# A change to a kernel

A Trainium2 kernel in raw Bass. Each change is traced through the code before it is run; then its result is given, and at the end why.

## The inputs

From the reference program:

~~~python
D_MODEL = 1024
BATCH = 1
SEQ = 256
DEPTH = 2
N_MIXERS = 4
RMS_EPS = 1e-6
LN_EPS = 1e-5
MLA_HEADS = 16
MLA_Q_RANK = 384
MLA_KV_RANK = 256
MLA_NOPE = 64
MLA_ROPE = 32
MLA_V = 64
ROPE_BASE = 10000.0
Q_BLOCK = 128
LRU_WIDTH = D_MODEL
LRU_HEADS = 8
LRU_HEAD_DIM = LRU_WIDTH // LRU_HEADS
CONV_WIDTH = 4
LRU_C = 8.0
POOL_WINDOWS = (2, 4, 8, 16)
POOL_GROUP = D_MODEL // len(POOL_WINDOWS)
GMLP_WIDTH = D_MODEL
GMLP_GROUPS = 4
GMLP_GROUP_DIM = GMLP_WIDTH // GMLP_GROUPS
GMLP_CHUNK = 128
D_FF = 3584
N_EXPERTS = 8
TOP_K = 2
MOE_BLOCK = 256
kernel_name = "hybrid_interleaved_mla_rglru_pool_gmlp_moe"
~~~

The reference program's inputs, by name, type and shape:

~~~text
x: float32 [1, 256, 1024]
positions: int32 [1, 256]
norm_mix: float32 [2, 1024]
norm_ffn: float32 [2, 1024]
norm_final: float32 [1024]
mla_w_in: float32 [1, 1024, 672]
mla_q_norm: float32 [1, 384]
mla_kv_norm: float32 [1, 256]
mla_w_uq: float32 [1, 384, 1536]
mla_w_ukv: float32 [1, 256, 2048]
mla_w_o: float32 [1, 1024, 1024]
lru_w_in: float32 [1, 1024, 2048]
lru_conv_w: float32 [1, 4, 1024]
lru_conv_b: float32 [1, 1024]
lru_w_a: float32 [1, 8, 128, 128]
lru_b_a: float32 [1, 1024]
lru_w_x: float32 [1, 8, 128, 128]
lru_b_x: float32 [1, 1024]
lru_lam: float32 [1, 1024]
lru_w_out: float32 [1, 1024, 1024]
pool_w_grp: float32 [0, 4, 256, 256]
pool_scale: float32 [0, 1024]
gmlp_w_in: float32 [0, 1024, 2048]
gmlp_ln_g: float32 [0, 1024]
gmlp_ln_b: float32 [0, 1024]
gmlp_w_s: float32 [0, 4, 128, 128]
gmlp_b_s: float32 [0, 4, 128]
gmlp_w_out: float32 [0, 1024, 1024]
ffn_w_gate: float32 [1, 1024, 3584]
ffn_w_up: float32 [1, 1024, 3584]
ffn_w_down: float32 [1, 3584, 1024]
moe_w_router: float32 [1, 1024, 8]
moe_w_gate: float32 [1, 8, 1024, 3584]
moe_w_up: float32 [1, 8, 1024, 3584]
moe_w_down: float32 [1, 8, 3584, 1024]
~~~

## The kernel

This version passes the check below. Parts that the changes do not touch are left out, as marked.

~~~python
from contextlib import ExitStack
import numpy as np
import concourse.bass as bass
from concourse import mybir
F32 = mybir.dt.float32
F32R = mybir.dt.float32r
BF16 = mybir.dt.bfloat16
I32 = mybir.dt.int32
ALU = mybir.AluOpType
ACT = mybir.ActivationFunctionType
AX = mybir.AxisListType.X
P = 128
BANK = 512
# ... lines 14 to 16 left out
def trunk(nc, x, positions, norm_mix, norm_ffn, norm_final, mla_w_in, mla_q_norm, mla_kv_norm,
# ... lines 18 to 20 left out
    T, D = x.shape[1], x.shape[2]
    TT, KT = T // P, D // P
# ... lines 23 to 30 left out
    F = ffn_w_gate.shape[2]
    E = moe_w_router.shape[2]
    STEPS = F // BANK
    SLOT_TOKENS = P
    SLOTS = 6
    UNIT = 2048
    CONV = lru_conv_w.shape[1]
    assert T == 256 and D == 1024 and F % BANK == 0 and LAT == 672
    with ExitStack() as ctx:
        def sb(stack, name, shape, dt):
            return stack.enter_context(nc.sbuf_tensor(name, shape, dt))
        def sem(name):
            return ctx.enter_context(nc.semaphore(name))
# ... lines 44 to 46 left out
        res = sb(ctx, "res", [P, TT, D], F32)
# ... lines 48 to 54 left out
        rstd = sb(ctx, "rstd", [P, 4], F32)
# ... lines 56 to 58 left out
        psum = ctx.enter_context(nc.psum_tensor("psum", [P, 8, BANK], F32))
        with ExitStack() as s:
            gain_mla = sb(s, "gain_mla", [P, D], F32)
            xn_mla = sb(s, "xn_mla", [P, TT, D], F32)
# ... lines 63 to 67 left out
        with ExitStack() as s:
            gain_ffn = sb(s, "gain_ffn", [P, D], F32)
            xn_ffn = sb(s, "xn_ffn", [P, TT, D], F32)
            xTh_ffn = sb(s, "xTh_ffn", [P, KT, T], F32R)
            xTl_ffn = sb(s, "xTl_ffn", [P, KT, T], F32R)
            hid_f = sb(s, "hid_f", [P, TT, BANK], F32)
            hTh_f = sb(s, "hTh_f", [P, TT, 4, P], F32R)
            hTl_f = sb(s, "hTl_f", [P, TT, 4, P], F32R)
        with ExitStack() as s:
            gain_lru = sb(s, "gain_lru", [P, 2 * D], F32)
            xn_lru = sb(s, "xn_lru", [P, TT, D], F32)
# ... lines 79 to 85 left out
            sp_t = sb(s, "sp_t", [P, 8, KT], F32)
        with ExitStack() as s:
            xTh_moe = sb(s, "xTh_moe", [P, KT, T], F32R)
            xTl_moe = sb(s, "xTl_moe", [P, KT, T], F32R)
            xn_hi = sb(s, "xn_hi", [P, TT, D], F32R)
            hid_m = sb(s, "hid_m", [P, BANK], F32)
# ... lines 92 to 95 left out
            before = sb(s, "before", [P, P], F32)
# ... lines 97 to 99 left out
            wr = sb(s, "wr", [P, KT, E], F32)
            wr_hi = sb(s, "wr_hi", [P, KT, E], F32R)
            wr_lo = sb(s, "wr_lo", [P, KT, E], F32R)
            rt = sb(s, "rt", [P, 8, TT, E], F32)
# ... lines 104 to 109 stand in the diff
            with ExitStack() as s2:
# ... lines 111 to 117 stand in the diff
        rows = k[:, 0].rearrange("p h c -> p (h c)")[:, 0:P]
        angle_area = q[:, 1].rearrange("p h c -> p (h c)")
        pos_area = q[0:TT, 0].rearrange("p h c -> p (h c)")
        pos_f, pos_i = pos_area[:, 0:P], pos_area[:, P:2 * P].bitcast(I32)
        turns = angle_area[:, 0:2 * TT * HALF].rearrange("p (n t c) -> p n t c", n=2, t=TT)
        red = angle_area[:, P:P + 2 * TT * HALF].rearrange("p (n t c) -> p n t c", n=2, t=TT)
        rope_area = res[:, 1, LAT:LAT + HEADS * HALF].rearrange("p (h c) -> p h c", c=HALF)
        qkT = gain_mla.rearrange("p (b n) -> p b n", b=2)
        v = xn_mla
        probs = res[:, 0, 0:6 * P].rearrange("p (b n) -> p b n", b=2)
        probs_T = res[:, 1, 0:6 * P].rearrange("p (b n) -> p b n", b=2)
        att = res[:, 0, 6 * P:8 * P].rearrange("p (a b) -> p a b", b=32)
# ... lines 130 to 132 left out
        decay = gain_lru.rearrange("p (c t) -> p c t", t=T)
        drive = x_br[:, :, CONV - 1:]
        CB, BA, LAM = 32, 40, 56
        states = xn_lru.rearrange("p a (c t) -> p (a c) t", t=T)
# ... lines 137 to 139 left out
        landed = [sem(f"landed{n}") for n in range(SLOTS)]
        hi_done = [sem(f"hi_done{n}") for n in range(SLOTS)]
        lo_done = [sem(f"lo_done{n}") for n in range(SLOTS)]
        used = [sem(f"used{n}") for n in range(SLOTS)]
        FFN_BASE = 2
        LRU_BASE = FFN_BASE + STEPS
        MOE_BASE = [LRU_BASE + (13 - s + SLOTS - 1) // SLOTS for s in range(SLOTS)]
        def mla_use(n):
            return n % SLOTS, n // SLOTS + 1
        def lru_use(n):
            return n % SLOTS, LRU_BASE + n // SLOTS + 1
        x_in = [sem(f"x_in{t}") for t in range(TT)]
        x_again = sem("x_again")
# ... lines 153 to 160 stand in the diff
        mult_in = sem("mult_in")
        mult_ready = sem("mult_ready")
        small_in = sem("small_in")
        gain_in = [sem(f"gain_in{n}") for n in range(6)]
# ... lines 165 to 167 left out
        xn_ready = sem("xn_ready")
# ... lines 169 to 197 left out
        o_hi = sem("o_hi")
        o_lo = sem("o_lo")
        heads_over = sem("heads_over")
# ... lines 201 to 206 stand in the diff
        fT_ps = sem("fT_ps")
        fT_hi = sem("fT_hi")
        fT_lo = sem("fT_lo")
        pads = sem("pads")
        sp_exp = sem("sp_exp")
        sp_in = sem("sp_in")
# ... lines 213 to 228 left out
        out_ps = sem("out_ps")
# ... lines 230 to 257 left out
        out_ready = sem("out_ready")
# ... lines 259 to 263 left out
        W_IN, W_UQ, W_UKV, W_O = 0, 3, 6, 8
# ... lines 265 to 270 left out
        L_X, L_AX, L_G, L_OUT = 0, 4, 5, 9
# ... lines 272 to 275 left out
        ffn_v = [ffn_w_gate.rearrange("e (h k p) (j f) -> e h j p k f", h=2, p=P, f=BANK),
# ... lines 277 to 283 left out
        def load(sp, use, src):
            s, n = use
            if not isinstance(n, int) or n > 1:
                sp.wait_ge(lo_done[s], n - 1)
            a, b = src.shape[1], src.shape[2]
            dst = raw[:, s, 0:a * b].rearrange("p (a b) -> p a b", b=b)
            sp.dma_start(dst, src).then_inc(landed[s], 16)
        def split_hi(act, use, width=UNIT):
            s, n = use
            act.wait_ge(landed[s], n * 16)
            if not isinstance(n, int) or n > 1:
                act.wait_ge(used[s], n - 1)
            act.activation(w_hi[:, s, 0:width], raw[:, s, 0:width], ACT.Copy).then_inc(hi_done[s], 1)
        def split_lo(eng, use, width=UNIT):
            s, n = use
            eng.wait_ge(hi_done[s], n)
            eng.tensor_tensor(w_lo[:, s, 0:width], raw[:, s, 0:width], w_hi[:, s, 0:width].bitcast(F32),
                              ALU.subtract).then_inc(lo_done[s], 1)
# ... lines 302 to 314 left out
        def transpose_tokens(pe, phase, src):
            for t in range(TT):
                pe.wait_ge(xn_ready, TT * phase + t + 1)
# ... lines 318 to 323 left out
        def xT_high(act, phase, dst):
            for t in range(TT):
                for h in range(2):
                    act.wait_ge(xT_ps, 4 * phase + 2 * t + h + 1)
# ... lines 328 to 330 left out
        def xT_low(dve, phase, dst, high):
            for t in range(TT):
                for h in range(2):
                    dve.wait_ge(xT_hi, 4 * phase + 2 * t + h + 1)
                    area = (slice(None), slice(4 * h, 4 * h + 4), slice(t * P, (t + 1) * P))
                    dve.tensor_tensor(dst[area], psum[:, 2 * t + h].rearrange("p (a b) -> p a b", b=P),
                                      high[area].bitcast(F32), ALU.subtract).then_inc(xT_lo, 1)
        block = ctx.enter_context(nc.Block())
        @block.sync
        def _(sp):
            for t in range(TT):
# ... lines 342 to 350 stand in the diff
                s, c = lru_use(n)
                if n != L_AX:
                    load(sp, (s, c), lru_units[n])
                    continue
                sp.wait_ge(lo_done[s], c - 1)
                half = UNIT // 2
                sp.dma_start(raw[:, s, 0:half].rearrange("p (h j) -> p h j", j=P),
                             lru_w_a[0].rearrange("h i j -> i h j")).then_inc(landed[s], 16)
                sp.dma_start(raw[:, s, half:UNIT].rearrange("p (h j) -> p h j", j=P),
                             lru_w_x[0].rearrange("h i j -> i h j")).then_inc(wx_landed, 16)
            def moe_loads(e, j, step):
                for s in range(SLOTS):
                    load(sp, (s, step + (MOE_BASE[s] + 1)), moe_v[s // 2][e, s % 2, j])
            with sp.Fori(0, E) as e:
                with sp.Fori(0, STEPS) as j:
                    moe_loads(e, j, e * STEPS + j)
            sp.wait_ge(plan_ready, 1)
            n_pass = sp.value_load(n_pass_i[0:1, 0:1], min_val=1, max_val=2)
            with sp.If(n_pass > 1):
                with sp.Fori(0, E) as e:
                    with sp.Fori(0, STEPS) as j:
                        moe_loads(e, j, e * STEPS + j + E * STEPS)
            for t in range(TT):
                sp.wait_ge(out_ready, t + 1)
                sp.dma_start(out[0, t * P:(t + 1) * P, :], xn_out[:, t, :]).then_inc(stored, 16)
            sp.wait_ge(stored, 16 * TT)
        @block.gpsimd
        def _(pool):
            links = [0]
            def link(ins):
                links[0] += 1
                ins.then_inc(pool_link, 1)
                pool.wait_ge(pool_link, links[0])
            def gain(n, dst, src):
                pool.dma_start(dst, src.partition_broadcast(P)).then_inc(gain_in[n], 16)
            gain(0, gain_mla[:], norm_mix[0])
            for n, w in enumerate([lru_conv_w[0].rearrange("w (c p) -> (w c) p", p=P)]
                                  + [a[0].rearrange("(c p) -> c p", p=P)
                                     for a in (lru_conv_b, lru_b_a, lru_b_x, lru_lam)]):
                at = 0 if n == 0 else 24 + 8 * n
                pool.dma_start(rows[at:at + w.shape[0], :], w).then_inc(small_in, 16)
# ... lines 392 to 394 left out
            pool.affine_select(out=ident[:], in_=ident[:], compare_op=ALU.not_equal, fill=1.0, base=0,
                               pattern=[[-1, P]], channel_multiplier=1).then_inc(const, 1)
            pool.affine_select(out=mask[:, P:2 * P], in_=mask[:, P:2 * P], compare_op=ALU.is_ge,
# ... lines 398 to 411 stand in the diff
            pool.dma_start(gain_mla[:, 0:QR], mla_q_norm[0].partition_broadcast(P)).then_inc(gain_in[1], 16)
            pool.dma_start(gain_mla[:, QR:QR + KVR], mla_kv_norm[0].partition_broadcast(P)).then_inc(gain_lat, 16)
            for n in range(W_UQ, W_UKV):
                split_lo(pool, mla_use(n), UQ)
            pool.wait_ge(trig_ready, 1)
            def rope(t, src, dst, width, areas):
                sin = trig[:, 0, t].unsqueeze(1).broadcast_to([P, width, HALF])
                cos = trig[:, 1, t].unsqueeze(1).broadcast_to([P, width, HALF])
# ... lines 420 to 425 left out
                link(pool.tensor_tensor(dst[:, :, 0:HALF], a, b, ALU.subtract))
                link(pool.tensor_tensor(a, x2, cos, ALU.mult))
                link(pool.tensor_tensor(dst[:, :, HALF:ROPE], a, c, ALU.add))
            def areas(t, width):
# ... lines 430 to 437 stand in the diff
            for t in range(TT):
                pool.wait_ge(q_copied, 3 * (t + 1))
                qr = q[:, t, :, NOPE:QK]
                rope(t, qr, qr, HEADS, areas(t, HEADS))
                pool.tensor_copy(k[:, t, :, NOPE:QK],
                                 latent[:, t, QR + KVR:LAT].unsqueeze(1).broadcast_to([P, HEADS, ROPE])
# ... lines 444 to 463 stand in the diff
            pool.wait_ge(moe_const, 2)
            pool.affine_select(out=before[:], in_=before[:], compare_op=ALU.is_gt, fill=0.0, base=0,
                               pattern=[[1, P]], channel_multiplier=-1).then_inc(moe_const, 1)
            pool.iota(slot_no[:], pattern=[[1, SLOT_TOKENS]], base=0, channel_multiplier=0,
                      allow_small_or_imprecise_dtypes=True).then_inc(moe_const, 1)
# ... lines 469 to 475 stand in the diff
                return s, step + (MOE_BASE[s] + 1)
            with pool.Fori(0, n_pass) as p:
                with pool.Fori(0, E * STEPS - 1) as j:
                    split_lo(pool, pool_use(5, p * (E * STEPS) + j))
                    split_lo(pool, pool_use(1, p * (E * STEPS) + j + 1))
# ... lines 481 to 489 stand in the diff
                return act.activation(dst, src, ACT.Copy)
            for n in range(W_IN, W_UQ):
                split_hi(act, mla_use(n), IN_TILES[n][1] * LAT)
            xT_high(act, 0, xTh_mla)
            for n in range(W_UQ, W_UKV):
                split_hi(act, mla_use(n), UQ)
            act.wait_ge(angles, 1)
            act.activation(trig[:], red[:], ACT.Sin).then_inc(trig_ready, 1)
            for t in range(TT):
                for b, (c0, c1) in enumerate([(0, BANK), (BANK, LAT)]):
                    if t == TT - 1 and b == 1:
                        act.wait_ge(used[mla_use(W_UQ - 1)[0]], 1)
# ... lines 502 to 504 left out
            for n in range(W_UKV, W_O):
                split_hi(act, mla_use(n), UKV)
# ... lines 507 to 511 left out
            for t in range(TT):
                for b in range(3):
                    if t == TT - 1 and b == 2:
                        act.wait_ge(used[mla_use(W_UKV - 1)[0]], mla_use(W_UKV - 1)[1])
                    else:
                        act.wait_ge(q_ps, 3 * t + b + 1)
                    copy(q[:, t].rearrange("p h c -> p (h c)")[:, b * BANK:(b + 1) * BANK],
                         psum[:, Q_BANKS[t][b]]).then_inc(q_copied, 1)
            for n in range(W_O, W_O + 2):
# ... lines 521 to 528 left out
            for n in range(W_O + 2, W_O + 4):
                split_hi(act, mla_use(n))
# ... lines 531 to 533 left out
            def exps(h):
                act.wait_ge(max_ready, h + 1)
                b = h % 2
                for r, (c0, c1) in enumerate([(0, P), (P, 3 * P)]):
                    act.activation(probs[:, b, c0:c1], probs[:, b, c0:c1], ACT.Exp, scale=SCALE,
# ... lines 539 to 546 left out
            for i in range(HEADS + 5):
                if 0 <= i - 2 < HEADS:
                    exps(i - 2)
                if 0 <= i - 3 < HEADS:
                    pT_copy(i - 3)
                if i < HEADS:
# ... lines 553 to 575 stand in the diff
            xT_high(act, 2, xTh_lru)
            split_hi(act, lru_use(L_G))
            def x_copy(c):
                s, n = lru_use(L_X + c // 2)
                if c % 2 == 0:
                    act.wait_ge(xbr_ps, c // 2 + 1)
                else:
                    act.wait_ge(used[s], n)
# ... lines 584 to 589 left out
            def sigmoids(c):
                if c < KT - 1:
                    act.wait_ge(ri_ps, c + 1)
                else:
                    act.wait_ge(used[s_ax[0]], s_ax[1])
# ... lines 595 to 597 left out
            def gate_copy(c):
                s, n = lru_use(L_G + c // 2)
                if c % 2 == 0:
                    act.wait_ge(gate_ps, c // 2 + 1)
                else:
                    act.wait_ge(used[s], n)
                copy(gate_br[:, c, :], psum[:, 4 + c % 4, 0:T]).then_inc(gate_copied, 1)
            SPLITS = {2: L_G + 1, 4: L_G + 2, 6: L_G + 3, 8: L_OUT, 9: L_OUT + 1, 10: L_OUT + 2}
# ... lines 606 to 614 left out
            for h in range(2):
                s4 = slice(4 * h, 4 * h + 4)
                act.wait_ge(log_a, 4 * h + 4)
                act.activation(states[:, s4], decay[:, s4], ACT.Tanh, scale=-1.0).then_inc(a_ready, 1)
                act.activation(decay[:, s4], decay[:, s4], ACT.Exp).then_inc(a_ready, 1)
# ... lines 620 to 641 left out
            for t in range(TT):
                copy(xn_hi[:, t], xn_moe[:, t]).then_inc(xnh_ready, 1)
# ... lines 644 to 646 left out
            act.activation(rs[:, 3], rs[:, 2], ACT.Exp).then_inc(top_exp, 1)
# ... lines 648 to 659 left out
            def step_work(step, more=True, first=None, last=None):
                if first is not None:
                    act.wait_ge(used[5], use(5, step)[1] - 1)
                    for b in range(2):
                        copy(y_hi[:, b * BANK:(b + 1) * BANK], psum[:, 4 + b]).then_inc(y_hi_s, 1)
                split_hi(act, use(4, step))
                act.wait_ge(mg_ps, step + 1)
                act.activation(hid_m[:, 0:256], psum[:, 0, 0:256], ACT.Tanh, scale=0.5).then_inc(m_tanh, 1)
                split_hi(act, use(5, step))
                act.wait_ge(used[1], use(1, step)[1])
                act.activation(hid_m[:, 256:512], psum[:, 2, 0:256], ACT.Tanh, scale=0.5).then_inc(m_tanh, 1)
# ... lines 671 to 690 left out
            with act.Fori(0, n_pass) as p:
# ... lines 692 to 696 left out
                act.wait_ge(used[5], use(5, p * (E * STEPS))[1] + (E * STEPS - 1))
                for b in range(2):
                    copy(y_hi[:, b * BANK:(b + 1) * BANK], psum[:, 4 + b]).then_inc(y_hi_s, 1)
# ... lines 700 to 703 left out
        def _(pe):
# ... lines 705 to 836 left out
            with pe.Fori(0, STEPS) as i:
                def half_layer(w, t, bank, marks):
                    if t == 0:
                        for s in (2 * w, 2 * w + 1):
                            ready(pe, (s, i + FFN_BASE + 1))
                    tok = slice(t * P, (t + 1) * P)
                    product(pe, psum[:, bank], [
                        (xTh_ffn[:, a, tok], xTl_ffn[:, a, tok], unit(w_hi, 2 * w + a // 4, BANK)[:, a % 4],
                         unit(w_lo, 2 * w + a // 4, BANK)[:, a % 4]) for a in range(KT)], marks=marks)
                def transpose_hidden(t):
                    pe.wait_ge(f_hid, i * TT + (t + 1))
                    for a in range(4):
                        mm = pe.transpose(psum[:, 2 * t, a * P:(a + 1) * P], hid_f[:, t, a * P:(a + 1) * P], ident[:])
                    mm.then_inc(fT_ps, 1)
                def down(t, b, marks):
                    product(pe, psum[:, 4 + 2 * t + b], [
                        (hTh_f[:, t, a], hTl_f[:, t, a],
                         unit(w_hi, 4 + a // 2, D)[:, a % 2, b * BANK:(b + 1) * BANK],
                         unit(w_lo, 4 + a // 2, D)[:, a % 2, b * BANK:(b + 1) * BANK]) for a in range(4)],
                        start=False, stop=False, marks=marks)
                half_layer(0, 0, 0, {KT - 1: fg_ps})
                half_layer(1, 0, 1, {KT - 1: fu_ps})
                half_layer(0, 1, 2, {3: used[0], 7: used[1]})
                transpose_hidden(0)
                half_layer(1, 1, 3, {3: used[2], 7: used[3]})
                for s in (4, 5):
                    ready(pe, (s, i + FFN_BASE + 1))
# ... lines 864 to 870 stand in the diff
            transpose_tokens(pe, 2, xn_lru)
            pe.wait_ge(xT_lo, 12)
            def channels(first, c, bank, done):
                s, n = lru_use(first + c // 2)
# ... lines 875 to 877 left out
                product(pe, psum[:, bank, 0:T], [
                    (unit(w_hi, s, 256)[:, a, cols], unit(w_lo, s, 256)[:, a, cols], xTh_lru[:, a], xTl_lru[:, a])
                    for a in range(KT)], marks={KT - 1: done if c % 2 == 0 else used[s]})
            def gates_of(c):
                s, n = lru_use(L_AX)
# ... lines 883 to 887 left out
                for g in range(2):
                    wg_hi = unit(w_hi, s, P)[:, g * KT + c]
                    wg_lo = unit(w_lo, s, P)[:, g * KT + c]
                    product(pe, psum[:, 2 + c % 2, g * T:(g + 1) * T],
                            [(wg_hi, wg_lo, xch[:, c % 2], xcl[:, c % 2])],
                            marks={} if g == 0 else {0: ri_ps if c < KT - 1 else used[s]})
            for i in range(KT + 2):
                if i < KT:
                    if i >= 2:
                        pe.wait_ge(xbr_copied, i - 1)
                    channels(L_X, i, i % 2, xbr_ps)
# ... lines 899 to 941 left out
            def expert_step(step, first=None, last=None):
# ... lines 943 to 956 left out
                def down(f, b, marks):
                    product(pe, psum[:, 4 + b], [
                        (hTh_m[:, 2 * f + a], hTl_m[:, 2 * f + a],
                         unit(w_hi, 4 + f, D)[:, a, b * BANK:(b + 1) * BANK],
                         unit(w_lo, 4 + f, D)[:, a, b * BANK:(b + 1) * BANK]) for a in range(2)],
                        start=False, stop=False, marks=marks)
# ... lines 963 to 1001 left out
            with pe.Fori(0, n_pass) as p:
# ... lines 1003 to 1008 left out
                with pe.Fori(0, E) as e:
                    count, step = p * (E + 1) + e, p * (E * STEPS) + e * STEPS
# ... lines 1011 to 1013 left out
                    with pe.Fori(1, STEPS - 1) as j:
                        expert_step(p * (E * STEPS) + e * STEPS + j)
                    expert_step(step + (STEPS - 1), last=count)
# ... lines 1017 to 1019 left out
        def _(dve):
            links = [0]
            var_count = [0]
            def link(ins):
                links[0] += 1
                ins.then_inc(link_s, 1)
                dve.wait_ge(link_s, links[0])
                return ins
            def inverse_rms(n, src, scratch, width, at=0):
                for i in range(n):
                    link(dve.tensor_tensor_reduce(scratch[i], src[i], src[i], 1.0, 0.0, ALU.mult, ALU.add,
                                                  sumsq[:, at + i:at + i + 1]))
                s = slice(at, at + n)
                link(dve.tensor_scalar(rstd[:, s], sumsq[:, s], 1.0 / width, RMS_EPS, ALU.mult, ALU.add))
# ... lines 1034 to 1045 stand in the diff
                dve.wait_ge(rows_ps, 2)
                link(dve.tensor_copy(pos_col[:], psum[:, 0, 0:TT]))
                dve.sem_inc(cols_ready, 1)
                dve.tensor_copy(par[:], psum[:, 1, 0:64]).then_inc(cols_ready, 1)
# ... lines 1050 to 1056 left out
                for n, shift in enumerate([0.0, 0.25]):
                    tn = turns[:, n]
                    link(dve.tensor_scalar(tn, ang[:], 1.0 / two_pi, shift, ALU.mult, ALU.add))
                    link(dve.tensor_scalar(tn, tn, ROUND, None, ALU.add))
                    link(dve.tensor_scalar(tn, tn, -ROUND, None, ALU.add))
                    src = ang[:]
                    for c in (c1, c2, c3):
                        link(dve.scalar_tensor_tensor(out=red[:, n], in0=tn, scalar=-c, in1=src,
                                                      op0=ALU.mult, op1=ALU.add))
                        src = red[:, n]
                link(dve.tensor_scalar(red[:, 1], red[:, 1], float(np.pi / 2), None, ALU.add))
                pi = float(np.nextafter(np.float32(np.pi), np.float32(0)))
# ... lines 1069 to 1075 stand in the diff
            dve.wait_ge(lat_ready, 2 * TT)
            parts = [(0, QR), (QR, QR + KVR)]
            for n, (c0, c1) in enumerate(parts):
                inverse_rms(TT, [latent[:, t, c0:c1] for t in range(TT)],
                            [v[:, t, c0:c1] for t in range(TT)], c1 - c0, at=n * TT)
            dve.wait_ge(gain_in[1], 16)
            dve.wait_ge(gain_lat, 16)
            for t in range(TT):
                for n, (c0, c1) in enumerate(parts):
                    ins = dve.scalar_tensor_tensor(
                        out=latent[:, t, c0:c1], in0=latent[:, t, c0:c1],
                        scalar=rstd[:, n * TT + t:n * TT + t + 1], in1=gain_mla[:, c0:c1],
# ... lines 1088 to 1092 left out
            for t in range(TT):
                for b, n in enumerate([4, 1]):
                    dve.wait_ge(c_hi_s, 2 * t + b + 1)
                    area = (slice(None), slice(4 * b, 4 * b + n), slice(t * P, (t + 1) * P))
                    dve.tensor_tensor(c_lo[area], psum[:, 2 * t + b, 0:n * P].rearrange("p (a b) -> p a b", b=P),
                                      c_hi[area].bitcast(F32), ALU.subtract).then_inc(c_lo_s, 1)
            for n in range(W_UKV, W_O):
                split_lo(dve, mla_use(n), UKV)
            for n in range(W_O, W_O + 2):
                split_lo(dve, mla_use(n))
            for t in range(TT):
                for b in (2, 3):
                    if t == TT - 1 and b == 3:
                        dve.wait_ge(used[mla_use(W_O - 1)[0]], mla_use(W_O - 1)[1])
# ... lines 1107 to 1112 left out
            for n in range(W_O + 2, W_O + 4):
                split_lo(dve, mla_use(n))
            def maxima(h):
# ... lines 1116 to 1119 left out
                for r, (c0, c1) in enumerate([(0, P), (P, 3 * P)]):
                    link(dve.tensor_tensor_reduce(probs[:, b, c0:c1], psum[:, 2 + b, c0:c1],
                                                  mask[:, 2 * P - (c1 - c0):2 * P], 1.0,
                                                  -BIG, ALU.add, ALU.max, mx[:, 2 * b + r:2 * b + r + 1]))
# ... lines 1124 to 1132 left out
            def o_low(g):
                dve.wait_ge(o_hi, g + 1)
                dve.tensor_tensor(xTl_mla[:, g, :], psum[:, 6 + g % 2, 0:T], xTh_mla[:, g, :].bitcast(F32),
                                  ALU.subtract).then_inc(o_lo, 1)
            for i in range(HEADS + 5):
                if 0 <= i - 1 < HEADS:
                    maxima(i - 1)
                if 0 <= i - 2 < HEADS:
                    normalize(i - 2)
                if i >= 6 and i % 2 == 0:
# ... lines 1143 to 1180 stand in the diff
            dve.wait_ge(sp_exp, 1)
            link(dve.tensor_scalar(sp_t[:, 3], sp_t[:, 0], 2.0, None, ALU.add))
            link(dve.reciprocal(sp_t[:, 3], sp_t[:, 3]))
            link(dve.tensor_tensor(sp_t[:, 3], sp_t[:, 0], sp_t[:, 3], ALU.mult))
            link(dve.tensor_tensor(sp_t[:, 4], sp_t[:, 3], sp_t[:, 3], ALU.mult))
            link(dve.memset(sp_t[:, 5], 0.0))
            for n in range(9, 0, -1):
                link(dve.scalar_tensor_tensor(out=sp_t[:, 5], in0=sp_t[:, 5], scalar=1.0 / (2 * n + 1),
                                              in1=sp_t[:, 4], op0=ALU.add, op1=ALU.mult))
            link(dve.scalar_tensor_tensor(out=sp_t[:, 5], in0=sp_t[:, 5], scalar=1.0, in1=sp_t[:, 3],
                                          op0=ALU.add, op1=ALU.mult))
# ... lines 1192 to 1204 stand in the diff
                if c == 0:
                    dve.wait_ge(pads, 1)
                link(dve.tensor_scalar(states[:, c], x_br[:, c, 0:T], par[:, c:c + 1], par[:, CB + c:CB + c + 1],
                                       ALU.mult, ALU.add))
                for w in range(1, CONV):
                    ins = dve.scalar_tensor_tensor(out=states[:, c], in0=x_br[:, c, w:w + T],
                                                   scalar=par[:, w * KT + c:w * KT + c + 1], in1=states[:, c],
                                                   op0=ALU.mult, op1=ALU.add)
# ... lines 1213 to 1215 left out
            def xc_low(c):
                dve.wait_ge(xc_hi, c + 1)
                dve.tensor_tensor(xcl[:, c % 2], states[:, c], xch[:, c % 2].bitcast(F32),
                                  ALU.subtract).then_inc(xc_lo, 1)
            def drive_and_log(c):
                dve.wait_ge(ri_ready, 2 * c + 2)
                link(dve.tensor_tensor(drive[:, c], drive[:, c], states[:, c], ALU.mult))
                dve.tensor_scalar(decay[:, c], decay[:, c], sp_t[:, 7, c:c + 1], None,
# ... lines 1224 to 1231 left out
            for c in range(KT):
                dve.wait_ge(a_ready, 2 * (c // 4 + 1))
                link(dve.tensor_tensor(a_sq[:], decay[:, c], decay[:, c], ALU.mult))
                dve.scalar_tensor_tensor(out=states[:, c], in0=a_sq[:], scalar=1.0, in1=states[:, c],
                                         op0=ALU.add, op1=ALU.mult).then_inc(mult_in, 1)
                dve.wait_ge(mult_in, c + 1)
            for h in range(2):
# ... lines 1239 to 1241 left out
                for c in range(4 * h, 4 * h + 4):
                    dve.tensor_tensor_scan(states[:, c], decay[:, c], drive[:, c], 0.0, ALU.mult,
                                           ALU.add).then_inc(state_ready, 1)
# ... lines 1245 to 1249 left out
            for h in range(2):
                s4 = slice(4 * h, 4 * h + 4)
                dve.wait_ge(yT_hi, h + 1)
# ... lines 1253 to 1261 stand in the diff
            for s in (0, 3):
                split_lo(dve, (s, MOE_BASE[s] + 1))
            dve.wait_ge(logit_ps, TT)
# ... lines 1265 to 1267 left out
            for t in range(TT):
                link(dve.tensor_tensor(xn_lo[:, t], xn_moe[:, t], xn_hi[:, t].bitcast(F32), ALU.subtract))
# ... lines 1270 to 1272 left out
            def first_of_max(src, top, tmp, hot):
                link(dve.tensor_reduce(top, src, AX, ALU.max))
                link(dve.tensor_tensor(tmp, src, spread(top), ALU.is_equal))
                link(dve.scalar_tensor_tensor(out=tmp, in0=tmp, scalar=-64.0, in1=expert_no[:], op0=ALU.mult,
                                              op1=ALU.add))
# ... lines 1278 to 1280 left out
            link(dve.scalar_tensor_tensor(out=rt[:, 3], in0=rt[:, 2], scalar=-BIG, in1=lg, op0=ALU.mult,
                                          op1=ALU.add))
            first_of_max(rt[:, 3], rs[:, 1], rt[:, 1], rt[:, 4])
            dve.tensor_tensor(rs[:, 2], rs[:, 1], rs[:, 0], ALU.subtract).then_inc(top_diff, 1)
            dve.tensor_tensor(rt[:, 6], rt[:, 2], rt[:, 4], ALU.add).then_inc(mask_ready, 1)
            dve.wait_ge(top_exp, 1)
            link(dve.tensor_scalar(rs[:, 4], rs[:, 3], 1.0, None, ALU.add))
# ... lines 1288 to 1299 left out
            dve.tensor_scalar(n_pass_i[:], rs[0:1, 6, 0:1], float(SLOT_TOKENS), 1.0, ALU.is_gt,
                              ALU.add).then_inc(plan_ready, 1)
            dve.sem_inc(added, 1)
# ... lines 1303 to 1308 left out
            def xg_low(n):
                for b in range(2):
                    dve.wait_ge(xg_hi_s, n * 2 + (b - 1))
                    dve.tensor_tensor(xg_lo[:, 4 * b:4 * b + 4, :], psum[:, 6 + b].rearrange("p (a b) -> p a b", b=P),
                                      xg_hi[:, 4 * b:4 * b + 4, :].bitcast(F32), ALU.subtract).then_inc(xg_lo_s, 1)
            def use(s, step):
                return s, step + (MOE_BASE[s] + 1)
            def y_low(n):
                for b in range(2):
                    cols = slice(b * BANK, (b + 1) * BANK)
                    dve.wait_ge(y_hi_s, n * 2 + (b - 1))
                    dve.tensor_tensor(y_lo[:, cols], psum[:, 4 + b], y_hi[:, cols].bitcast(F32),
                                      ALU.subtract).then_inc(y_lo_s, 1)
            def add_results(count, e, t):
                for b in range(2):
                    dve.wait_ge(comb_ps, count * 4 + (2 * t + b + 1))
                    r = res[:, t, b * BANK:(b + 1) * BANK]
                    dve.scalar_tensor_tensor(out=r, in0=psum[:, 6 + b], scalar=gates[:, t, bass.ds(e, 1)],
                                             in1=r, op0=ALU.mult, op1=ALU.add).then_inc(added, 1)
            def step_work(step, more=True, first=None, last=None):
                def silu(f):
                    cols = slice(256 * f, 256 * (f + 1))
                    dve.wait_ge(m_tanh, step * 2 + (f + 1))
                    dve.scalar_tensor_tensor(out=hid_m[:, cols], in0=hid_m[:, cols], scalar=1.0,
                                             in1=psum[:, 2 * f, 0:256], op0=ALU.add, op1=ALU.mult).then_inc(m_mid, 1)
                def times_up(f):
# ... lines 1335 to 1338 left out
                    else:
                        dve.wait_ge(used[3], use(3, step)[1])
# ... lines 1341 to 1343 left out
                def hT_low(f):
                    dve.wait_ge(mT_hi, step * 2 + (f + 1))
                    dve.tensor_tensor(hTl_m[:, 2 * f:2 * f + 2], psum[:, 2 * f, 256:512].rearrange("p (a b) -> p a b", b=P),
                                      hTh_m[:, 2 * f:2 * f + 2].bitcast(F32), ALU.subtract).then_inc(mT_lo, 1)
# ... lines 1348 to 1368 left out
                if more:
                    for s in (2, 3):
                        split_lo(dve, use(s, step + 1))
            def expert_work(p, e, more):
                step, count = p * (E * STEPS) + e * STEPS, p * (E + 1) + e
                step_work(step, first=(count, e))
                with dve.Fori(1, STEPS - 1) as j:
                    step_work(step + j)
                step_work(step + (STEPS - 1), more=more, last=(count, e))
            dve.sem_inc(pass_over, 1)
            with dve.Fori(0, n_pass) as p:
# ... lines 1380 to 1382 left out
                with dve.Fori(0, E - 1) as e:
# ... lines 1384 to 1389 left out
                dve.wait_ge(added, p * (4 * (E + 1)) + 4 * (E + 1) + 1)
                dve.tensor_scalar(key[:, :, 0:E], key[:, :, 0:E], float(-SLOT_TOKENS), None,
                                  ALU.add).then_inc(pass_over, 1)
# ... lines 1393 to 1400 stand in the diff
        "moe_w_gate", "moe_w_up", "moe_w_down"]
def kernel(**inputs):
    import numpy as _np
# ... lines 1404 to 1416 left out
~~~

## The check

Each version is built for the chip and then run in the instruction-level simulator with its race detector on. The run must end, and the outputs must be finite and agree with the reference within bounds. A version can fail by a data race, a semaphore race, a deadlock, NaN or inf, wrong values, a read of memory that it has not written, or a refusal by the build. The simulator fills memory that was never written with NaN and refuses most reads of bytes that still belong to an earlier tile.

## Change 1, to the kernel above

~~~diff
--- before.py
+++ after.py
@@ -104,6 +104,7 @@
             rs = sb(s, "rs", [P, 8, TT], F32)
             key = sb(s, "key", [P, TT, E + 1], F32)
             gates = sb(s, "gates", [P, TT, E + 1], F32)
+            gain_out = sb(s, "gain_out", [P, D], F32)
             with ExitStack() as s2:
                 gain_moe = sb(s2, "gain_moe", [P, D], F32)
                 xn_moe = sb(s2, "xn_moe", [P, TT, D], F32)
@@ -111,7 +112,6 @@
                 y_hi = sb(s2, "y_hi", [P, D], F32R)
                 y_lo = sb(s2, "y_lo", [P, D], F32R)
             with ExitStack() as s2:
-                gain_out = sb(s2, "gain_out", [P, D], F32)
                 xn_out = sb(s2, "xn_out", [P, TT, D], F32)
         latent = res[:, :, 0:LAT]
         c_hi, c_lo = xTh_mla, xTl_mla
@@ -153,8 +153,6 @@
         gain_lat = sem("gain_lat")
         wx_landed = sem("wx_landed")
         ffn_added = sem("ffn_added")
-        lru_added = sem("lru_added")
-        moe_over = sem("moe_over")
         pass_over = sem("pass_over")
         var_ready = sem("var_ready")
         rstd_ready = sem("rstd_ready")
@@ -201,6 +199,7 @@
         proj_ps = sem("proj_ps")
         fg_ps = sem("fg_ps")
         fu_ps = sem("fu_ps")
+        fd_ps = sem("fd_ps")
         f_tanh = sem("f_tanh")
         f_mid = sem("f_mid")
         f_hid = sem("f_hid")
@@ -342,9 +341,11 @@
                 sp.dma_start(res[:, t, :], x[0, t * P:(t + 1) * P, :]).then_inc(x_in[t], 16)
             for n in range(len(mla_units)):
                 load(sp, mla_use(n), mla_units[n])
+            for s in range(SLOTS):
+                load(sp, (s, FFN_BASE + 1), ffn_v[s // 2][0, s % 2, 0])
             sp.wait_ge(heads_over, 1)
             sp.dma_start(res[:], x[0].rearrange("(t p) d -> p t d", p=P)).then_inc(x_again, 16)
-            with sp.Fori(0, STEPS) as i:
+            with sp.Fori(1, STEPS) as i:
                 for s in range(SLOTS):
                     load(sp, (s, i + FFN_BASE + 1), ffn_v[s // 2][0, s % 2, i])
             for n in range(len(lru_units)):
@@ -398,14 +399,19 @@
                                fill=-BIG, base=0, pattern=[[-1, P]], channel_multiplier=1).then_inc(const, 1)
             pool.memset(zeros[:], 0.0).then_inc(const, 1)
             link(pool.memset(half[:], -0.5))
-            def inverse_roots(n, at=0, width=TT):
-                pool.wait_ge(var_ready, n)
+            roots = [0]
+            def inverse_roots(at, width):
+                roots[0] += 1
+                pool.wait_ge(var_ready, roots[0])
                 r = rstd[:, at:at + width]
                 pool.tensor_tensor(r, r, half[:, 0:1].broadcast_to([P, width]), ALU.pow).then_inc(rstd_ready, 1)
+            def token_roots():
+                for t in range(TT):
+                    inverse_roots(t, 1)
             for n in range(HALF):
                 f = float(np.float32(10000.0) ** np.float32(-n / HALF))
                 pool.memset(inv_freq[:, n:n + 1], f).then_inc(const, 1)
-            inverse_roots(1)
+            token_roots()
             for n in (1, 2):
                 split_lo(pool, mla_use(n), IN_TILES[n][1] * LAT)
             pool.wait_ge(xn_ready, TT)
@@ -430,8 +436,8 @@
                 return [k[:, t, 0:width, NOPE + 16 * 0:NOPE + 16], k[:, t, 0:width, NOPE + 16:NOPE + 32],
                         rope_area[:, 0:width, :]]
             pool.wait_ge(lat_ready, 4)
-            inverse_roots(2)
-            inverse_roots(3, at=TT)
+            inverse_roots(0, TT)
+            inverse_roots(TT, TT)
             for t in range(TT):
                 kr = latent[:, t, QR + KVR:LAT].unsqueeze(1)
                 rope(t, kr, kr, 1, areas(t, 1))
@@ -444,20 +450,20 @@
                                  ).then_inc(qk_ready, 1)
             pool.wait_ge(heads_over, 1)
             gain(2, gain_ffn[:], norm_ffn[0])
-            inverse_roots(4)
+            token_roots()
             with pool.Fori(0, STEPS) as i:
                 split_lo(pool, (SLOTS - 1, i + FFN_BASE + 1))
             pool.wait_ge(xn_ready, 2 * TT)
             gain(3, gain_lru[:, 0:D], norm_mix[1])
             pool.wait_ge(ffn_added, 1)
             pool.memset(x_br[:, :, 0:CONV - 1], 0.0).then_inc(pads, 1)
-            inverse_roots(5)
+            token_roots()
             for n in [L_AX] + [L_G + i for i in range(4)] + [L_OUT + i for i in range(4)]:
                 split_lo(pool, lru_use(n))
             split_lo(pool, (1, MOE_BASE[1] + 1))
             pool.wait_ge(yT_lo, 2)
-            pool.wait_ge(lru_added, 1)
             gain(4, gain_moe[:], norm_ffn[1])
+            gain(5, gain_out[:], norm_final)
             pool.dma_start(wr[:], moe_w_router[0].rearrange("(k p) e -> p k e", p=P)).then_inc(wr_in, 16)
             pool.memset(ones[:], 1.0).then_inc(moe_const, 1)
             pool.memset(before[:], 1.0).then_inc(moe_const, 1)
@@ -469,7 +475,7 @@
             pool.iota(expert_no[:], pattern=[[0, TT], [1, E]], base=0, channel_multiplier=0,
                       allow_small_or_imprecise_dtypes=True).then_inc(moe_const, 1)
             pool.memset(key[:], -1.0).then_inc(moe_const, 1)
-            inverse_roots(6)
+            token_roots()
             pool.wait_ge(plan_ready, 1)
             n_pass = pool.value_load(n_pass_i[0:1, 0:1], min_val=1, max_val=2)
             def pool_use(s, step):
@@ -481,9 +487,7 @@
                 split_lo(pool, pool_use(5, p * (E * STEPS) + (E * STEPS - 1)))
                 with pool.If(n_pass > p + 1):
                     split_lo(pool, pool_use(1, p * (E * STEPS) + E * STEPS))
-            pool.wait_ge(moe_over, 1)
-            gain(5, gain_out[:], norm_final)
-            inverse_roots(7)
+            token_roots()
         @block.scalar
         def _(act):
             def copy(dst, src):
@@ -553,23 +557,25 @@
                     qk_copy(i)
                 if i >= 6 and i % 2 == 0:
                     o_high((i - 6) // 2)
+            for s in (0, 1):
+                split_hi(act, (s, FFN_BASE + 1))
+            act.wait_ge(sp_in, 1)
+            act.activation(sp_t[:, 0], sp_t[:, 1], ACT.Exp, scale=-1.0).then_inc(sp_exp, 1)
             xT_high(act, 1, xTh_ffn)
+            for s in (2, 3):
+                split_hi(act, (s, FFN_BASE + 1))
             with act.Fori(0, STEPS) as i:
-                for s in range(4):
-                    split_hi(act, (s, i + FFN_BASE + 1))
+                split_hi(act, (4, i + FFN_BASE + 1))
                 act.wait_ge(fg_ps, i + 1)
                 act.activation(hid_f[:, 0], psum[:, 0], ACT.Tanh, scale=0.5).then_inc(f_tanh, 1)
-                for s in range(4, 6):
-                    split_hi(act, (s, i + FFN_BASE + 1))
+                split_hi(act, (5, i + FFN_BASE + 1))
                 act.wait_ge(used[1], i + FFN_BASE + 1)
                 act.activation(hid_f[:, 1], psum[:, 2], ACT.Tanh, scale=0.5).then_inc(f_tanh, 1)
                 for t in range(TT):
                     act.wait_ge(fT_ps, i * TT + t + 1)
                     copy(hTh_f[:, t], psum[:, 2 * t].rearrange("p (a b) -> p a b", b=P)).then_inc(fT_hi, 1)
-            for n in range(L_X, L_AX):
-                split_hi(act, lru_use(n))
-            act.wait_ge(sp_in, 1)
-            act.activation(sp_t[:, 0], sp_t[:, 1], ACT.Exp, scale=-1.0).then_inc(sp_exp, 1)
+                    for s in (2 * t, 2 * t + 1):
+                        split_hi(act, (s, i + FFN_BASE + 2))
             s_ax = lru_use(L_AX)
             act.wait_ge(wx_landed, 16)
             split_hi(act, s_ax)
@@ -864,7 +870,7 @@
                 pe.wait_ge(fT_lo, i * TT + 1)
                 down(0, 0, {})
                 transpose_hidden(1)
-                down(0, 1, {})
+                down(0, 1, {3: fd_ps})
                 pe.wait_ge(fT_lo, i * TT + 2)
                 down(1, 0, {})
                 down(1, 1, {1: used[4], 3: used[5]})
@@ -1034,12 +1040,11 @@
                 dve.sem_inc(var_ready, 1)
                 var_count[0] += 1
                 dve.wait_ge(rstd_ready, var_count[0])
-            def norm(phase, xn, gain, arrived, done=xn_ready):
-                inverse_rms(TT, [res[:, t] for t in range(TT)], [xn[:, t] for t in range(TT)], D)
+            def norm(t, xn, gain, arrived, done=xn_ready):
+                inverse_rms(1, [res[:, t]], [xn[:, t]], D, at=t)
                 dve.wait_ge(arrived, 16)
-                for t in range(TT):
-                    dve.scalar_tensor_tensor(out=xn[:, t], in0=res[:, t], scalar=rstd[:, t:t + 1], in1=gain[:],
-                                             op0=ALU.mult, op1=ALU.mult).then_inc(done, 1)
+                dve.scalar_tensor_tensor(out=xn[:, t], in0=res[:, t], scalar=rstd[:, t:t + 1], in1=gain[:],
+                                         op0=ALU.mult, op1=ALU.mult).then_inc(done, 1)
             def rope_angles():
                 dve.wait_ge(small_in, 16 * 6)
                 dve.tensor_copy(pos_f, pos_i).then_inc(cols_ready, 1)
@@ -1069,7 +1074,7 @@
                 dve.tensor_scalar(red[:], red[:], pi, -pi, ALU.min, ALU.max).then_inc(angles, 1)
             for t in range(TT):
                 dve.wait_ge(x_in[t], 16)
-            norm(0, xn_mla, gain_mla, gain_in[0])
+                norm(t, xn_mla, gain_mla, gain_in[0])
             split_lo(dve, mla_use(0), IN_TILES[0][1] * LAT)
             xT_low(dve, 0, xTl_mla, xTh_mla)
             rope_angles()
@@ -1143,38 +1148,16 @@
                     o_low((i - 6) // 2)
             dve.wait_ge(o_ps, HEADS // 2)
             dve.sem_inc(heads_over, 1)
-            def add_projection(done, last_use):
-                for t in range(TT):
-                    for b in range(2):
-                        if t == TT - 1 and b == 1:
-                            dve.wait_ge(used[last_use[0]], last_use[1])
-                        else:
-                            dve.wait_ge(done, 2 * t + b + 1)
-                        r = res[:, t, b * BANK:(b + 1) * BANK]
-                        link(dve.tensor_tensor(r, r, psum[:, 2 * t + b], ALU.add))
-            dve.wait_ge(x_again, 16)
-            add_projection(proj_ps, mla_use(W_O + 3))
-            norm(1, xn_ffn, gain_ffn, gain_in[2])
-            xT_low(dve, 1, xTl_ffn, xTh_ffn)
-            with dve.Fori(0, STEPS) as i:
-                for s in range(5):
-                    split_lo(dve, (s, i + FFN_BASE + 1))
-                for t in range(TT):
-                    dve.wait_ge(f_tanh, i * TT + (t + 1))
-                    dve.scalar_tensor_tensor(out=hid_f[:, t], in0=hid_f[:, t], scalar=1.0, in1=psum[:, 2 * t],
-                                             op0=ALU.add, op1=ALU.mult).then_inc(f_mid, 1)
-                    dve.wait_ge(f_mid, i * TT + (t + 1))
-                    if t == 0:
-                        dve.wait_ge(fu_ps, i + 1)
+            def add_projection(t, done, last_use):
+                for b in range(2):
+                    if t == TT - 1 and b == 1:
+                        dve.wait_ge(used[last_use[0]], last_use[1])
                     else:
-                        dve.wait_ge(used[3], i + FFN_BASE + 1)
-                    dve.scalar_tensor_tensor(out=hid_f[:, t], in0=hid_f[:, t], scalar=0.5, in1=psum[:, 2 * t + 1],
-                                             op0=ALU.mult, op1=ALU.mult).then_inc(f_hid, 1)
-                    dve.wait_ge(fT_hi, i * TT + (t + 1))
-                    dve.tensor_tensor(hTl_f[:, t], psum[:, 2 * t].rearrange("p (a b) -> p a b", b=P),
-                                      hTh_f[:, t].bitcast(F32), ALU.subtract).then_inc(fT_lo, 1)
-            for n in range(L_X, L_AX):
-                split_lo(dve, lru_use(n))
+                        dve.wait_ge(done, 2 * t + b + 1)
+                    r = res[:, t, b * BANK:(b + 1) * BANK]
+                    link(dve.tensor_tensor(r, r, psum[:, 2 * t + b], ALU.add))
+            for s in (0, 1):
+                split_lo(dve, (s, FFN_BASE + 1))
             dve.scalar_tensor_tensor(out=sp_t[:, 1], in0=par[:, LAM:LAM + KT], scalar=-1.0,
                                      in1=par[:, LAM:LAM + KT], op0=ALU.mult, op1=ALU.max).then_inc(sp_in, 1)
             link(dve.tensor_scalar(sp_t[:, 2], par[:, LAM:LAM + KT], -1.0, 0.0, ALU.mult, ALU.max))
@@ -1192,13 +1175,50 @@
             link(dve.scalar_tensor_tensor(out=sp_t[:, 6], in0=sp_t[:, 5], scalar=2.0, in1=sp_t[:, 2],
                                           op0=ALU.mult, op1=ALU.add))
             link(dve.tensor_scalar(sp_t[:, 7], sp_t[:, 6], -8.0, None, ALU.mult))
-            dve.wait_ge(used[5], FFN_BASE + STEPS)
-            for t in range(TT):
+            dve.wait_ge(x_again, 16)
+            for t in range(TT):
+                add_projection(t, proj_ps, mla_use(W_O + 3))
+                norm(t, xn_ffn, gain_ffn, gain_in[2])
+            xT_low(dve, 1, xTl_ffn, xTh_ffn)
+            for s in (2, 3):
+                split_lo(dve, (s, FFN_BASE + 1))
+            def f_silu(i, t):
+                dve.wait_ge(f_tanh, i * TT + (t + 1))
+                dve.scalar_tensor_tensor(out=hid_f[:, t], in0=hid_f[:, t], scalar=1.0, in1=psum[:, 2 * t],
+                                         op0=ALU.add, op1=ALU.mult).then_inc(f_mid, 1)
+            def f_times_up(i, t):
+                dve.wait_ge(f_mid, i * TT + (t + 1))
+                if t == 0:
+                    dve.wait_ge(fu_ps, i + 1)
+                else:
+                    dve.wait_ge(used[3], i + FFN_BASE + 1)
+                dve.scalar_tensor_tensor(out=hid_f[:, t], in0=hid_f[:, t], scalar=0.5, in1=psum[:, 2 * t + 1],
+                                         op0=ALU.mult, op1=ALU.mult).then_inc(f_hid, 1)
+            def f_hT_low(i, t):
+                dve.wait_ge(fT_hi, i * TT + (t + 1))
+                dve.tensor_tensor(hTl_f[:, t], psum[:, 2 * t].rearrange("p (a b) -> p a b", b=P),
+                                  hTh_f[:, t].bitcast(F32), ALU.subtract).then_inc(fT_lo, 1)
+            with dve.Fori(0, STEPS) as i:
+                split_lo(dve, (4, i + FFN_BASE + 1))
+                f_silu(i, 0)
+                f_times_up(i, 0)
+                f_silu(i, 1)
+                f_hT_low(i, 0)
+                split_lo(dve, (0, i + FFN_BASE + 2))
+                f_times_up(i, 1)
+                split_lo(dve, (1, i + FFN_BASE + 2))
+                f_hT_low(i, 1)
+                for s in (2, 3):
+                    split_lo(dve, (s, i + FFN_BASE + 2))
+            for t in range(TT):
+                if t == 0:
+                    dve.wait_ge(fd_ps, STEPS)
+                else:
+                    dve.wait_ge(used[5], FFN_BASE + STEPS)
                 for b in range(2):
                     r = res[:, t, b * BANK:(b + 1) * BANK]
                     link(dve.tensor_tensor(r, r, psum[:, 4 + 2 * t + b], ALU.add))
-            dve.sem_inc(ffn_added, 1)
-            norm(2, xn_lru, gain_lru[:, 0:D], gain_in[3])
+                norm(t, xn_lru, gain_lru[:, 0:D], gain_in[3])
             xT_low(dve, 2, xTl_lru, xTh_lru)
             def conv(c):
                 dve.wait_ge(xbr_copied, c + 1)
@@ -1253,9 +1273,9 @@
                 dve.tensor_tensor(xTl_lru[:, s4], states[:, s4], xTh_lru[:, s4].bitcast(F32),
                                   ALU.subtract).then_inc(yT_lo, 1)
             split_lo(dve, (2, MOE_BASE[2] + 1))
-            add_projection(out_ps, lru_use(L_OUT + 3))
-            dve.sem_inc(lru_added, 1)
-            norm(3, xn_moe, gain_moe, gain_in[4])
+            for t in range(TT):
+                add_projection(t, out_ps, lru_use(L_OUT + 3))
+                norm(t, xn_moe, gain_moe, gain_in[4])
             xT_low(dve, 3, xTl_moe, xTh_moe)
             dve.wait_ge(wr_hi_s, 1)
             dve.tensor_tensor(wr_lo[:], wr[:], wr_hi[:].bitcast(F32), ALU.subtract).then_inc(wr_lo_s, 1)
@@ -1393,8 +1413,8 @@
                 with dve.If(n_pass > p + 1):
                     for s in (0, 2, 3):
                         split_lo(dve, use(s, p * (E * STEPS) + E * STEPS))
-            dve.sem_inc(moe_over, 1)
-            norm(4, xn_out, gain_out, gain_in[5], out_ready)
+            for t in range(TT):
+                norm(t, xn_out, gain_out, gain_in[5], out_ready)
 _INS = ["x", "positions", "norm_mix", "norm_ffn", "norm_final", "mla_w_in", "mla_q_norm", "mla_kv_norm",
         "mla_w_uq", "mla_w_ukv", "mla_w_o", "lru_w_in", "lru_conv_w", "lru_conv_b", "lru_w_a", "lru_b_a",
         "lru_w_x", "lru_b_x", "lru_lam", "lru_w_out", "ffn_w_gate", "ffn_w_up", "ffn_w_down", "moe_w_router",
~~~

### Trace

1. The hunks in order.
- `gain_out` moves from the third inner MoE stack to the outer one.
- Semaphores `lru_added` and `moe_over` go, and `fd_ps` comes. `ffn_added` stays declared.
- sp: the step-0 FFN loads (six slots, use 3) move ahead of `heads_over`, and the loop starts at 1.
- pool: `inverse_roots` counts its own calls, and `token_roots` makes one call per token tile. The waits on `lru_added` and `moe_over` go, and gain 5 is loaded earlier.
- act: the FFN splits of slots 0 to 3 run one step ahead, and the `sp_exp` activation moves before the FFN.
- pe: `down(0, 1, {3: fd_ps})`.
- dve: `norm` handles one tile, and `add_projection` handles one tile. The `sp_t` chain moves before the FFN, and the FFN loop is reordered. The final FFN add is done per tile.
- dve: `sem_inc(ffn_added, 1)`, `sem_inc(lru_added, 1)` and `sem_inc(moe_over, 1)` are removed.

2. `gain_out`: is 4 KiB more a space problem? The total cannot be formed, since buffers are left out, and the growth is small. The move does keep `gain_out` from lying under `gain_moe`. Its new neighbours are written much later than the FFN, so that access is taken up in step 9.

3. sp's early loads: can they overwrite a slot still in use? `load` with n = 3 waits `lo_done[s]` for 2. MLA has 12 units on 6 slots, two uses each, so value 2 means the second use has been split out of `raw`. The splits of units 8 to 11 stand in dve before the head loop, so sp does not depend on `heads_over` for them. The loop then covers uses 4 to 9 for i = 1 to 6 (STEPS = 7). No gap and no duplicate.

4. The roots count: do `var_ready` and `rstd_ready` still match? Phase 0: dve raises `var_ready` to 1, waits `rstd_ready` 1, then 2 and 2. Pool's `token_roots` waits 1, then 2, on `rstd[:, 0:1]` and `rstd[:, 1:2]`. The latents take 3 (`at=0`, width 2) and 4 (`at=TT`, width 2), which matches `at=n * TT`. Phase 1 takes 5 and 6, and phase 2 needs 7 and 8. The numbers agree on both sides.

5. The advanced splits: do slot uses stay consistent? Before the loop, slots 0 to 3 get use 3. In trip i, slots 4 and 5 get i + 3, and slots 0 to 3 get i + 4. Trip 0: use 4; trip 3: use 7; trip 6: use 10 = LRU_BASE + 1, which is `lru_use(0..3)`, the units `L_X` to `L_AX`. That replaces the removed loops over `range(L_X, L_AX)` in act and dve. act's split waits `used[s]` for i + 3; PE raises `used[0]` and `used[1]` in `half_layer(0, 1, ...)` and `used[2]`, `used[3]` in `half_layer(1, 1, ...)`, both without needing act's next split. dve's `split_lo(0, i + 4)` waits `hi_done[0]`, which act gives after `fT_hi` of t = 0. PE's transpose of t = 0 needs only `f_hid` i*2+1, which dve gives first. No cycle inside the loop.

6. PSUM in the reordered loop: does dve read a bank that PE is writing? `f_hT_low(i, 0)` reads bank 0 after `fT_hi`. PE writes bank 0 again in the next trip, after waiting `fT_lo` for i*2+1. `f_silu(i, 1)` reads bank 2 after `f_tanh`, and PE transposes into bank 2 only after `f_hid`. After the loop, tile 0 reads banks 4 and 5 under `fd_ps` >= 7, while PE may still write 6 and 7; these are different banks, which the Trainium skill's PSUM page allows. It also says matmuls complete in program order, so `fd_ps` on the last product of `down(0, 1)` covers `down(0, 0)`.

7. `sp_t` written before the FFN: does it hit live MLA bytes? dve issues this after `o_ps` reaches 8 and `heads_over`. `q` and `k` are then finished, but `xTh_mla` and `xTl_mla` may still be read by the projection. Those follow `gain_mla` (4 KiB) and `xn_mla` (8 KiB) if the left-out lines keep that order, while `sp_t` is the last buffer of the LRU stack, behind large ones. The offsets lie in left-out lines, so no overlap can be shown. `sp_in` and `sp_exp` keep their order across act and dve.

8. The removed increment: who satisfies pool's wait now? Pool's context lines remain:
`pool.wait_ge(ffn_added, 1)`
`pool.memset(x_br[:, :, 0:CONV - 1], 0.0).then_inc(pads, 1)`
followed by `token_roots()`. Before the change, `dve.sem_inc(ffn_added, 1)` stood after the final FFN adds. The diff deletes that line, and the replacement has two adds, then `norm(t, xn_lru, gain_lru[:, 0:D], gain_in[3])`, with no increment. No other printed line increments `ffn_added`. `fd_ps` is a different semaphore, raised by PE. `ffn_added` therefore stays at 0.
Could the run continue without it? dve after the FFN: `norm(0, xn_lru, ...)` computes the sum of squares, raises `var_ready` to 7, and waits `rstd_ready` for 7. Pool has raised it to 6, in the phase-1 `token_roots`. The call that would give 7 is the `token_roots()` after the stuck wait. dve stops, `xn_ready` stays at 4, PE's `transpose_tokens(pe, 2, xn_lru)` waits for 5, act's `xT_high(act, 2, xTh_lru)` follows, and sp waits on slots. Every engine ends in a wait.

9. The remaining removals: `lru_added` and `moe_over` lose increment, wait and declaration together, so no wait is orphaned there. Pool's gain 4 and 5 loads are now guarded by `yT_lo` 2, but they stand after the stuck wait and are never reached.

10. Is anything met before the stop? Phase 1's `xn_ffn` writes follow the per-tile projection adds, under `proj_ps` or the last use. `gain(3, ...)` writes 4 KiB at the place of `gain_ffn`, after `xn_ready` 4, when dve has read it. dve's scratch `xn_lru` tile 0 follows `fd_ps` 7, by when PE has finished reading `xTh_ffn`. Nothing printed fails earlier.

11. Weighing: the orphaned wait on `ffn_added` is certain on every schedule, and pool, then dve, PE and act, halt between the FFN and the LRU. The overlap of `sp_t` is only possible and rests on unprinted offsets. The expected result is a hang.

Verdict before the run: it deadlocks (chance of passing: 3 in 100).

### Result

The version deadlocked.

~~~text
DeadlockException: Deadlock detected!
simulate(): machine quiescent with 53 timeline(s) still parked — deadlock:
  core 0 I-145: parked on SemWait { wait: SyncWait { sync_type: semaphore, id: 116, ant_name: Some("lo_done4"), wait_mode: sem_ge_imm, wait_value: Some(10), wait_reg: None }, receive_overhead_ns: 0 }
  core 0 I-2176: parked on SemWait { wait: SyncWait { sync_type: semaphore, id: 145, ant_name: Some("xn_ready"), wait_mode: sem_ge_imm, wait_value: Some(5), wait_reg: None }, receive_overhead_ns: 29 }
~~~

## Trying a fix

Step 8 holds. `xn_ready` parked at 5 is PE's phase-2 wait; `lo_done4` at 10 is sp loading LRU unit 10 before pool splits `L_AX`. Tile 0's norm also needs `token_roots()`, so restoring the removed `ffn_added` increment requires moving the roots ahead of pool's wait.

~~~diff
--- before.py
+++ after.py
@@ -456,7 +456,7 @@
             pool.wait_ge(xn_ready, 2 * TT)
             gain(3, gain_lru[:, 0:D], norm_mix[1])
+            token_roots()
             pool.wait_ge(ffn_added, 1)
             pool.memset(x_br[:, :, 0:CONV - 1], 0.0).then_inc(pads, 1)
-            token_roots()
             for n in [L_AX] + [L_G + i for i in range(4)] + [L_OUT + i for i in range(4)]:
                 split_lo(pool, lru_use(n))
@@ -1220,4 +1220,5 @@
                     link(dve.tensor_tensor(r, r, psum[:, 4 + 2 * t + b], ALU.add))
                 norm(t, xn_lru, gain_lru[:, 0:D], gain_in[3])
+            dve.sem_inc(ffn_added, 1)
             xT_low(dve, 2, xTl_lru, xTh_lru)
             def conv(c):
~~~

Pool answers `var_ready` 7 and 8 before it waits on `ffn_added`. The increment follows `used[5]` at 9 and both adds, so the pad memset stays behind the FFN reads, and `conv` needs `pads` only later. The root counts are unchanged. The main risk is a hidden race: pool's MoE writes now follow only `yT_lo` 2, and tile 0's `xn_moe` may overlay LRU buffers at unprinted offsets. A pass is more likely than not. Chance of passing: 76 in 100.

The patched version passed the check.

The run confirms that the hang is gone and shows no second fault; the patched version was not run on a chip. The patch cures the fault but adds order: `var_ready` 8 already follows `used[5]` and both adds, so after `token_roots()` the `ffn_added` wait adds only that pool goes on behind tile 1's norm in dve's queue. Dropping the wait there would also do. "Requires" is too strong: an increment after tile 0's adds also frees pool. With pool's old order, though, that increment would follow only `fd_ps` and not `used[5]`, so the pad memset could run while PE still reads `hTh_f` and `hTl_f` in `down(1, ...)`. Whether `x_br` lies over those buffers rests on left-out lines.

## Why change 1 failed

The rule comes from the code: a wait for at least 1 on a semaphore that no instruction raises never passes, and everything behind it on its queue stops too. Before the change, dve raised `ffn_added` after the final FFN adds and ahead of the phase-2 norm, so pool reached its roots in time. A chip would hang as well: the Trainium skill's page on hangs lists unsatisfiable semaphore waits as a cause.

The trace in hindsight. The forecast before the first run was right, by the right cause. Step 8 decided it, and step 1 already listed the removed increment with `ffn_added` still declared. Step 7 rested on offsets in left-out lines, and parts of steps 3 and 5 on left-out unit lists and `ready`; the patched version keeps the early `sp_t` chain, the moved loads and the reordered FFN loop, so in the simulator those doubts close, as does the forecast's worry over pool's MoE writes and `xn_moe`. What a chip does with them is not run. The trace named no second fault, and none showed.

To carry over. When a change deletes a semaphore increment, search every engine's queue for waits on that name, and check what stands behind such a wait on its queue.
